# A change to a kernel

A Trainium2 kernel in raw Bass. Each change is traced through the code before it is run; then its result is given, and at the end why.

## The inputs

From the reference program:

~~~python
D_MODEL = 1024
BATCH = 1
SEQ = 256
DEPTH = 2
DEC_BATCH = 8
DEC_SEQ = 1
PAST_LEN = 2048
PAGE_SIZE = 128
N_EVEN = (DEPTH + 1) // 2
N_ODD = DEPTH // 2
ALPHA = (2 * DEPTH) ** 0.25
BETA = (8 * DEPTH) ** -0.25
LN_EPS = 1e-5
MIX_WIDTH = D_MODEL
A_HEADS = 4
A_DK = 128
A_DV = 128
A_WIDTH = A_HEADS * A_DV
A_CHUNK = 64
B_WIDTH = MIX_WIDTH - A_WIDTH
POOL_SIZES = (2, 4, 8, 16)
B_GROUPS = len(POOL_SIZES)
B_GW = B_WIDTH // B_GROUPS
POOL_CTX = max(POOL_SIZES) - 1
IN_A_WIDTH = 2 * A_HEADS * A_DK + 2 * A_WIDTH + B_WIDTH
C_HEADS = 16
C_KV_HEADS = 2
C_GROUP = C_HEADS // C_KV_HEADS
C_HD = 64
WINDOW = 128
C_SCALE = C_HD ** -0.5
IN_C_WIDTH = (C_HEADS + 2 * C_KV_HEADS) * C_HD
N_MEM = 256
M_HEADS = 4
M_HD = D_MODEL // M_HEADS
M_SCALE = M_HD ** -0.5
PEER_HEADS = 8
N_KEYS = 128
N_EXPERTS = N_KEYS * N_KEYS
PEER_DQ = 256
PEER_TOPK = 16
PEER_BLOCK = 128
kernel_name = 'hybrid_hgrn2_pool_swa_peer_step'
F32 = jnp.float32
~~~

The reference program's inputs, by name, type and shape:

~~~text
x_prompt: float32 [1, 256, 1024]
x_sample: float32 [8, 1, 1024]
mem_prompt: float32 [1, 256, 1024]
state_hgrn: float32 [1, 8, 4, 128, 128]
state_pool: float32 [1, 8, 15, 512]
cache_swa_k: float32 [1, 8, 128, 2, 64]
cache_swa_v: float32 [1, 8, 128, 2, 64]
cache_mem_k: float32 [2, 8, 256, 4, 256]
cache_mem_v: float32 [2, 8, 256, 4, 256]
w_in_a: float32 [1, 1024, 2560]
hgrn_gamma: float32 [2, 512]
hgrn_norm_g: float32 [1, 512]
pool_w: float32 [1, 4, 128, 128]
pool_scale: float32 [1, 512]
w_out_a: float32 [1, 1024, 1024]
w_in_c: float32 [1, 1024, 1280]
attn_sinks: float32 [1, 16]
w_out_c: float32 [1, 1024, 1024]
mem_wq: float32 [2, 1024, 1024]
mem_wkv: float32 [2, 1024, 2048]
mem_wo: float32 [2, 1024, 1024]
peer_wq: float32 [2, 1024, 2048]
peer_subkeys: float32 [2, 8, 2, 128, 128]
peer_u: float32 [2, 16384, 1024]
peer_v: float32 [2, 16384, 1024]
ln_g: float32 [2, 3, 1024]
ln_b: float32 [2, 3, 1024]
~~~

## The kernel

This version passes the check below. Parts that the changes do not touch are left out, as marked.

~~~python
from contextlib import ExitStack
import concourse.bass as bass
from concourse import mybir
F32 = mybir.dt.float32
F32R = mybir.dt.float32r
F16 = mybir.dt.float16
U32 = mybir.dt.uint32
ALU = mybir.AluOpType
ACT = mybir.ActivationFunctionType
AX = mybir.AxisListType.X
P = 128
D = 1024
DC = D // P
TP = 256
TS = 8
T = TP + TS
# ... lines 17 to 22 left out
CHUNK = 64
# ... lines 24 to 28 left out
HD = 64
# ... lines 30 to 32 left out
PH = 8
TOPK = 16
NKEYS = 128
LOWEST = -3.0e38
SLOTS = 4
HC = DC // 2
KEYS_LATER = 3
C_ID, C_ONE, C_MEAN, C_HEAD, C_IOTA = (n * P for n in range(5))
# ... lines 41 to 43 left out
C_END = C_BLK + P // BLK
def hybrid_step(nc, io):
# ... lines 46 to 61 stand in the diff
    def __init__(self, nc, io, top):
        self.nc, self.io = nc, io
        self.sb = lambda name, shape, dt=F32, ctx=top: ctx.enter_context(nc.sbuf_tensor(name, shape, dt))
# ... lines 65 to 70 left out
        self.operand = (operand_hi, operand_lo)
# ... lines 72 to 81 left out
        self.u_product = nc.alloc_semaphore("u_half_product_done")
        self.v_split = nc.alloc_semaphore("v_half_slab_split")
# ... lines 84 to 88 left out
        self.count = {"vector": 0, "scalar": 0, "gpsimd": 0}
        self.stores = 0
        self.layer_sems = []
        self.hidden = nc.dram_tensor("decoded_hidden", (P, NKEYS * TS), F32, kind="Internal").ap()
        self.slabs = []
        kinds = {"projection": 0, "u": 0, "v": 0}
        for layer in range(LAYERS):
# ... lines 96 to 112 left out
    ident = property(lambda s: s.const[:, C_ID:C_ID + P])
# ... lines 114 to 116 left out
    iota = property(lambda s: s.const[:, C_IOTA:C_IOTA + P])
# ... lines 118 to 120 left out
    def sem(self, name):
        s = self.nc.alloc_semaphore(name)
        self.layer_sems.append(s)
        return s
    def end_layer(self):
        self.nc.clear_and_free_semaphores(self.layer_sems)
        self.layer_sems = []
        self.nc.all_engine_barrier()
    def link(self, engine, name, instruction, wait=True):
        sem = {"vector": self.vector_done, "scalar": self.scalar_done, "gpsimd": self.gpsimd_done}[name]
# ... lines 131 to 151 left out
    def wait_slab(self, engine, n):
        engine.wait_ge(self.slab_ready[n % SLOTS], 16 * (n // SLOTS + 1))
    def slab(self, n):
        return self.ring[:, n % SLOTS, :].rearrange("p (c m) -> p c m", c=DC)
# ... lines 156 to 158 left out
    def open_attention(self, layer, ctx):
        self.attention_at = (self.nc.sbuf_base + 31) // 32 * 32
        self.q = self.sb(f"query_T{layer}", [P, DC, T], ctx=ctx)
        self.mem_k = self.sb(f"mem_k_T{layer}", [P, DC, NMEM], ctx=ctx)
        self.mem_v = self.sb(f"mem_v{layer}", [P, NMEM // P, D], ctx=ctx)
    def open_caches(self, layer, ctx):
        self.cache = [self.sb(f"cache_k_T{layer}", [P, TS, DC, NMEM], ctx=ctx),
                      self.sb(f"cache_v{layer}", [P, TS, NMEM // P, D], ctx=ctx)]
        self.place_later_operand()
        self.rstd = self.sb(f"reciprocal_deviation{layer}", [P, T], ctx=ctx)
        self.keys_loaded = self.sem(f"cache_k_ready{layer}")
        self.values_loaded = [self.sem(f"cache_v_ready{layer}_{g}") for g in range(2)]
# ... lines 171 to 194 left out
def split_low(step, engine, n, halves):
    nc, k = step.nc, step.split_number[n]
    for g in halves:
        cs = slice(g * HC, (g + 1) * HC)
        engine.wait_ge(step.slab_hi_ready, 2 * k + g + 1)
        (nc.gpsimd if engine is nc.gpsimd else nc.vector).tensor_tensor(
            step.ring_lo[:, n % SLOTS, cs], step.slab(n)[:, cs], step.slab_hi[:, (k + 1) % 2, cs].bitcast(F32),
            ALU.subtract).then_inc(step.slab_lo_ready[g], 1)
def slabs_split(step, pool, n, halves=(0,)):
    for g in halves:
        pool.wait_ge(step.slab_lo_ready[g], step.split_number[n] + 1)
def product(step, pe, n, bank, s_part=None, operand=None, width=T, between=None, s_from=0):
    nc, k = step.nc, step.split_number[n]
    xh, xl = operand or step.operand
    wh, wl = step.slab_hi[:, (k + 1) % 2], step.ring_lo[:, n % SLOTS]
    out = step.ps[:, bank, 0:width]
    for c in range(DC):
        if c % HC == 0:
            pe.wait_ge(step.slab_lo_ready[c // HC], k + 1)
# ... lines 214 to 220 left out
        if between is not None and c == between[0]:
            between[1]()
    last.then_inc(step.product_done, 1)
# ... lines 224 to 231 stand in the diff
        number_slabs(step, self.base, DC + count)
        self.tag = tag = f"{'mixer' if which == 0 else 'cross'}_{layer}"
        self.sub = layer * 3 + which
        part = lambda n, k: room[:, n * T:(n + k) * T]
        self.squares = part(0, DC).rearrange("p (c t) -> p c t", c=DC)
        self.total, self.square_sum, self.minus_mean = part(DC, 1), part(DC + 1, 1), part(DC + 2, 1)
        self.rstd_q = part(DC + 3, 1)
        self.columns = room[:, (DC + 4) * T:(DC + 4) * T + 2 * count].rearrange("p (k w) -> p k w", w=2)
        self.mixed_hi = step.sem(f"mixed_chunk_hi_ready_{tag}")
        self.mixed_lo = step.sem(f"mixed_chunk_split_{tag}")
        self.res = step.sem(f"residual_chunk_ready_{tag}")
        self.added = step.sem(f"residual_chunk_added_{tag}")
        self.scaled_hi = step.sem(f"scaled_chunk_hi_ready_{tag}")
        self.scaled_lo = step.sem(f"scaled_chunk_split_{tag}")
        self.mean = step.sem(f"mean_ready_{tag}")
        self.centred = step.sem(f"centred_chunk_ready_{tag}")
        self.squared = step.sem(f"squared_chunk_ready_{tag}")
        self.summed = step.sem(f"squares_added_{tag}")
        self.var = step.sem(f"variance_ready_{tag}")
        self.std = step.sem(f"deviation_ready_{tag}")
        self.rstd_ready = step.sem(f"reciprocal_ready_{tag}")
        self.cols = step.sem(f"query_scale_shift_columns_copied_{tag}")
# ... lines 254 to 260 stand in the diff
        return self.step.ln[:, self.sub, 1, j:j + 1]
    def tensor(self, pe, late=None):
        step, nc = self.step, self.step.nc
        mean, var = step.ps[:, MEAN_BANK, 0:T], step.ps[:, VAR_BANK, 0:T]
        later = (step.later[:, 0], step.later[:, 1])
        def mean_product():
            pe.wait_ge(self.added, DC - 2)
            nc.tensor.matmul(mean, step.mean_d, self.total, start=True, stop=False)
            pe.wait_ge(self.res, DC)
            nc.tensor.matmul(mean, step.mean_d, step.x[:, DC - 1, :], start=False, stop=True).then_inc(self.mean, 1)
        for j in range(DC):
            if j >= 3:
                pe.wait_ge(self.res, j - 2)
# ... lines 274 to 279 stand in the diff
            product(step, pe, self.query + k, self.bank(k), self.scaled_lo if k == 0 else None, later, TX,
                    (3, mean_product) if k == 0 else None)
            if k == 1:
                for j in range(DC):
# ... lines 284 to 290 stand in the diff
            split_high(step, act, self.base)
        for c in range(self.chunks, DC):
            nc.scalar.activation(hi[:, c, :], step.mixed[:, c, :], ACT.Copy).then_inc(self.mixed_hi, 1)
# ... lines 294 to 297 left out
        for j in range(DC):
            split_high(step, act, self.base + j + 2)
            act.wait_ge(self.res, j + 1)
            nc.scalar.activation(step.later[:, 0, j, 0:T], step.x[:, j, :], ACT.Identity,
                                 scale=self.g(j)).then_inc(self.scaled_hi, 1)
# ... lines 303 to 305 left out
        def columns(k):
            act.wait_ge(step.product_done, step.product_count(self.query + k))
            nc.scalar.activation(self.columns[:, k, :], step.ps[:, self.bank(k), T:TX], ACT.Copy,
                                 scale=scale).then_inc(self.cols, 1)
        def shift(k):
            act.wait_ge(self.corrected, k + 1)
            nc.scalar.activation(result(k), result(k), ACT.Identity, bias=self.columns[:, k, 1:2]).then_inc(self.shifted, 1)
# ... lines 313 to 324 left out
        for n in range(6, self.count):
            split_high(step, act, self.query + n)
            columns(n - 2)
            while done < self.corrected_before(n - 1):
                shift(done)
# ... lines 330 to 335 stand in the diff
            done += 1
    @staticmethod
    def corrected_before(n):
        return 2 if n < 6 else min(2 * (n - 4), n - 2)
    def vector(self, dve, result, scale, after, ready=None):
        step, nc = self.step, self.step.nc
        hi, lo = step.operand
        for c in range(self.chunks, DC):
            dve.wait_ge(self.mixed_hi, c + 1 - self.chunks)
            nc.vector.tensor_tensor(lo[:, c, :], step.mixed[:, c, :], hi[:, c, :].bitcast(F32),
                                    ALU.subtract).then_inc(self.mixed_lo, 1)
            if c == self.chunks + HC - 1 and not self.split:
                split_low(step, dve, self.base, (1,))
        dve.wait_ge(self.mixed_hi, DC + 1 - self.chunks)
# ... lines 350 to 402 left out
    def gpsimd(self, pool):
        step, nc = self.step, self.step.nc
        x = step.x
        for j in range(DC + self.count):
# ... lines 407 to 409 left out
            if 1 <= c < DC - 1:
                pool.wait_ge(self.res, c + 1)
# ... lines 412 to 415 left out
        slabs_split(step, pool, self.query + self.count - 1)
# ... lines 417 to 423 stand in the diff
    NR = P // MH
    NQ = 2 * PH
    first = Fold(step, layer, 0, DC, cv[:].rearrange("p b m d -> p (b m d)"), 2, CHUNKS_AHEAD if layer % 2 else 0)
    step.used += 2 * DC
    at = lambda name, shape, offset, dt=F32: nc.alloc_sbuf_tensor_at(name + L, shape, dt, offset=step.attention_at + offset)
    step.big = at("expert_activations", [P, NKEYS, T], 0)
    flat = step.big[:].rearrange("p n t -> p (n t)")
    end = NKEYS * T
    qT = flat[:, end - NQ * T:].rearrange("p (k t) -> p k t", t=T)
    keys = flat[:, end - NQ * T - 8192:end - NQ * T - 8192 + NQ * P]
# ... lines 434 to 441 stand in the diff
    nothing = lambda n: None
    query = lambda k: step.q[:, k, :]
    peer_query = lambda k: qT[:, k, :]
# ... lines 445 to 451 stand in the diff
        pt = room[:, (1 - two) * D:(2 - two) * D].rearrange("p (a b t) -> p a b t", a=2, b=2)
        sm = step.sb("cross_small" + L, [P, 2, 2, 2], ctx=c1)
        ss = step.sb("cross_sample_p" + L, [P, NMEM], ctx=c1)
        ssm = step.sb("cross_sample_small" + L, [P, 2], ctx=c1)
# ... lines 456 to 477 left out
        s_dh = step.sem("cross_sample_output_hi_ready" + L)
# ... lines 479 to 484 stand in the diff
        @block.sync
        def _(sp):
# ... lines 487 to 493 left out
            for b in LATE_VALUES:
                if b == 0:
                    sp.wait_ge(first.shifted, DC)
                step.load_values(sp, layer, b, 1)
            for j in range(DC + NQ):
                step.load_until(sp, second.base + j + 1 + SLOTS)
                if j == DC:
# ... lines 501 to 506 stand in the diff
            pool.wait_ge(first.rstd_ready, 3)
# ... lines 508 to 512 left out
                                        step.ln[:, layer * 3, 1, j:j + 1], ALU.mult, ALU.add).then_inc(s_xg, 1)
            pool.wait_ge(s_zero, 1)
# ... lines 515 to 521 stand in the diff
                pe.wait_ge(first.shifted, 2 * h + 2)
                pe.wait_ge(first.read, 3 + h)
                if h >= 2:
                    pe.wait_ge(s_e, h - 1)
                for t in range(2):
                    for c in range(2):
                        last = nc.tensor.matmul(score_bank(h)[:, t * NMEM:(t + 1) * NMEM],
                                                step.q[:, 2 * h + c, t * P:(t + 1) * P], step.mem_k[:, 2 * h + c, :],
                                                start=(c == 0), stop=(c == 1))
                last.then_inc(s_s, 1)
# ... lines 532 to 615 left out
        def _(act):
# ... lines 617 to 662 left out
            def normed(n):
                j = n - 1
                if 0 <= j < DC:
                    act.wait_ge(s_x, j + 1)
                    nc.scalar.activation(step.x[:, j, :], step.x[:, j, :], ACT.Identity, scale=second.g(j),
                                         bias=second.b(j)).then_inc(s_n, 1)
# ... lines 669 to 675 stand in the diff
            link = lambda ins, wait=True: step.link(dve, "vector", ins, wait)
# ... lines 677 to 689 left out
            def head_low(h):
                dve.wait_ge(s_oh, h + 1)
                nc.vector.tensor_tensor(lo[:, 2 * h:2 * h + 2, 0:TP], value_bank(h).rearrange("p (d t) -> p d t", d=2),
                                        hi[:, 2 * h:2 * h + 2, 0:TP].bitcast(F32), ALU.subtract).then_inc(s_ol, 1)
# ... lines 694 to 714 left out
            nc.vector.tensor_copy(decoded(hi), turned).then_inc(s_dh, 1)
            dve.wait_ge(s_dh, 1)
            nc.vector.tensor_tensor(decoded(lo), turned, decoded(hi).bitcast(F32), ALU.subtract).then_inc(s_ol, 1)
            head_low(3)
            split_low(step, dve, second.base + 1, (1,))
            def scaled_and_low(n):
                if n < DC:
                    nc.vector.tensor_tensor(step.x[:, n, :], step.x[:, n, :], rstd_second, ALU.mult).then_inc(s_x, 1)
# ... lines 723 to 733 stand in the diff
        self.values_T = None
        self.read = step.sem(f"memory_chunk_copied{layer}")
        self.copied = step.sem(f"memory_value_chunk_copied{layer}")
        self.turned = step.sem(f"memory_value_chunk_transposed{layer}")
    def bank(self, k):
        return self.step.ps[:, self.bank_of + k % 2, :]
    def product(self, pe, k):
        if k >= 2:
            pe.wait_ge(self.read, k - 1)
# ... lines 743 to 753 left out
        step, nc = self.step, self.step.nc
# ... lines 755 to 762 left out
        step, nc = self.step, self.step.nc
# ... lines 764 to 767 left out
def hgrn_pool_mixer(step, layer):
    nc, io, ps = step.nc, step.io, step.ps
    H4 = HEADS_A
    NP, NS = H4 * TP, H4 * TS
    base = step.used
    with ExitStack() as ctx:
# ... lines 774 to 796 left out
        rows = sb("sample_value_key_rows", [NS, 2, P])
# ... lines 798 to 800 left out
        NB = 3
# ... lines 802 to 831 left out
        def operand(dve, i):
# ... lines 833 to 1043 left out
        base = step.used
# ... lines 1045 to 1407 left out
CHUNKS_AHEAD = 6
def window_mixer(step, layer):
    nc, io, ps = step.nc, step.io, step.ps
    base = step.used
    with ExitStack() as ctx:
# ... lines 1413 to 1479 left out
        base = step.used
        with ExitStack() as c1, nc.Block("window_prompt", no_gpsimd_drain=True) as block:
            NB = 3
            sc = sb("scores", [P, NB, 3 * P], c1)
# ... lines 1484 to 1557 left out
                def scores(h):
                    e, j, kv = h % 2, h // 2, h // (HEADS_C // KV)
                    rows = slice(e * HD, (e + 1) * HD)
                    if h >= 2:
                        pe.wait_ge(s_mk, h - 1)
                    nc.tensor.matmul(ps[:, h % 2, 0:P], step.q[rows, j, 0:P], kT[rows, kv, 0:P], start=True, stop=True)
                    nc.tensor.matmul(ps[:, h % 2, P:3 * P], step.q[rows, j, P:TP], kT[rows, kv, 0:TP], start=True,
                                     stop=True).then_inc(s_s, 1)
# ... lines 1566 to 1631 left out
            def _(dve):
# ... lines 1633 to 1654 left out
                def head_out(h):
                    e = h % 2
                    rows = slice(e * HD, (e + 1) * HD)
                    dve.wait_ge(s_o, h + 1)
                    nc.vector.tensor_copy(step.mixed[rows, h // 2, 0:TP], ps[rows, 4 + h % 2, 0:TP]).then_inc(s_oc, 1)
                def sample(h):
# ... lines 1661 to 1669 left out
                    elif h == SAMPLE_AT[3]:
# ... lines 1671 to 1673 left out
                        for e in range(2):
                            rows = slice(e * HD, (e + 1) * HD)
# ... lines 1676 to 1695 left out
            def _(act):
# ... lines 1697 to 1747 left out
                            chunk_high(c)
                memory.copy_transposed(act, 2 * DC - 1)
# ... lines 1750 to 1756 stand in the diff
        step.sb("room_of_expert_activations" + L, [P, NKEYS, T], ctx=ctx)
        big = step.big
        rows = step.sb("decoded_expert_rows" + L, [P, 2, TOPK // 2], U32, ctx=ctx)
        gates = step.sb("decoded_gates" + L, [P, TOPK // 2], ctx=ctx)
        ahead = tuple(step.sb(name + L, shape, F32R, ctx=ctx) for name, shape in
                      (("first_w_hi", [P, TP]), ("first_w_lo", [P, TP])))
        address = (nc.sbuf_base + 31) // 32 * 32
        ahead += (nc.alloc_sbuf_tensor_at("u_hi" + L, [P, 4, HC, P], F32R, offset=address),)
        flat = big[:].rearrange("p n t -> p (n t)")
# ... lines 1766 to 1773 stand in the diff
GATE_SCALE = 2.0 ** 14
# ... lines 1775 to 1777 left out
def groups_before(n):
# ... lines 1779 to 1789 stand in the diff
    gelu_part = step.squares[:, 3:5, 0:TP]
    at = 2 * PH * P
    def take(n, dt=F32):
        nonlocal at
        at += n
        v = scratch[:, at - n:at]
        return v if dt == F32 else v.bitcast(dt)
    padded = take(2 * PH * 32).rearrange("p (k n) -> p k n", n=32)
# ... lines 1798 to 1804 stand in the diff
        pick_s = step.sb("decoded_selections" + L, [P, 3, TOPK], ctx=c1)
        row_f = step.sb("decoded_rows_float" + L, [P, 2, TOPK], ctx=c1)
        token_of = step.sb("decoded_token" + L, [P, TS], ctx=c1)[:]
        rows = step.sb("one_hot_gates" + L, [P, NB, PIECES, GROUP, P], F16, ctx=c1)
        gate16 = step.sb("gates_half" + L, [P, TP], F16, ctx=c1)
        gate_parts = step.squares[:, 5:7].rearrange("p c t -> p (c t)")[:, 0:PIECES * TP].rearrange("p (w t) -> p w t", w=PIECES)
        den = step.sb("gate_sums" + L, [P, 3, PH], ctx=c1)
# ... lines 1812 to 1818 stand in the diff
        s_pad = step.sem("decoded_queries_placed" + L)
# ... lines 1820 to 1830 left out
        s_wm = step.sem("activations_gated" + L)
# ... lines 1832 to 1837 left out
        half_done = lambda n, g: 2 * (ub + n) + g + 1
        @block.sync
        def _(sp):
            with sp.Fori(1, NKEYS // SLOTS) as i:
                for s in range(SLOTS):
                    sp.wait_ge(step.u_product, half_done(SLOTS * i + s - SLOTS, 1))
# ... lines 1844 to 1846 left out
        def ready(i):
# ... lines 1848 to 1861 stand in the diff
        @block.tensor
        def _(pe):
            def scores(t):
                a, b = TILES[t]
                if t:
# ... lines 1867 to 1872 stand in the diff
                last.then_inc(s_sc, 1)
            def decoded_scores():
                pe.wait_ge(s_sr, 2)
                pe.wait_ge(s_pad, 1)
                for q in range(2):
                    for m in range(4):
                        for group in range(4):
                            k = 2 * (4 * (group % 2) + m) + q
                            last = nc.tensor.matmul(ps[32 * group:32 * group + 32, 2, q * P:(q + 1) * P], padded[:, k, :],
# ... lines 1882 to 1897 stand in the diff
            def transposes(t):
# ... lines 1899 to 1904 left out
            def gates(g):
# ... lines 1906 to 1910 left out
                for k in range(GROUP):
                    for w in range(PIECES):
# ... lines 1913 to 1922 stand in the diff
                elif t == 2:
                    decoded_scores()
                with pe.Fori(first // SLOTS, end // SLOTS) as i:
                    for s in range(SLOTS):
                        up(i, s, False)
            for n in range(PLAIN, NKEYS):
# ... lines 1929 to 1932 left out
                for g in groups_after(n):
# ... lines 1934 to 1944 stand in the diff
                act.wait_ge(step.u_product, half_done(SLOTS * i + s, 1))
                nc.scalar.activation(big[:, SLOTS * i + s, :], ps[:, s % 2, 0:T], ACT.Gelu_apprx_tanh).then_inc(s_g, 1)
            def gelu_in_parts(n):
                gated = GROUP * groups_before(n)
# ... lines 1949 to 1952 left out
                act.wait_ge(step.u_product, half_done(n, 1))
                if kth >= 2:
                    act.wait_ge(s_wm, kth - 1)
                nc.scalar.activation(gelu_part[:, kth % 2, 0:gated], bank[:, 0:gated], ACT.Gelu_apprx_tanh)
                nc.scalar.activation(big[:, n, gated:T], bank[:, gated:T], ACT.Gelu_apprx_tanh).then_inc(s_g, 1)
            def store_gates(n, g):
                act.wait_ge(s_gp, g + 1)
                nc.scalar.activation(big[:, n + 1:NKEYS, g * GROUP:(g + 1) * GROUP],
                                     ps[:, 2 + g % GBANKS, :].rearrange("p (k n) -> p n k", k=GROUP)[:, n + 1:NKEYS, :],
                                     ACT.Copy, scale=1.0 / GATE_SCALE).then_inc(s_gc, 1)
            def one_hot_columns(g):
# ... lines 1964 to 1969 left out
                act.wait_ge(s_ab, g // 2 + 1)
# ... lines 1971 to 1979 stand in the diff
                    high(*ahead, 0)
                    gelu(i, s)
                    high(*ahead, 1)
# ... lines 1983 to 2006 left out
        def _(dve):
# ... lines 2008 to 2015 left out
            part = take(PH * TOPK, U32).rearrange("p (h n) -> p h n", h=PH)
            partf = take(PH * TOPK).rearrange("p (h n) -> p h n", h=PH)
            cand2 = rest.rearrange("p k n -> p (k n)").rearrange("p (h n) -> p h n", h=PH)
            def route(t, heads, score, chosen):
                NQ, H = 2 * heads, slice(0, heads)
# ... lines 2021 to 2059 left out
                for half, (op, by) in enumerate(((ALU.logical_shift_right, 4), (ALU.bitwise_and, TOPK - 1))):
# ... lines 2061 to 2064 left out
                    link(nc.vector.tensor_tensor(eq, partf[:, H].rearrange("p h n -> p (h n)").unsqueeze(2).to_broadcast(wide),
                                                 iota[:, 0:TOPK].unsqueeze(1).to_broadcast(wide), ALU.is_equal))
                    e4 = cand[:, H].rearrange("p h (k a) -> p h k a", k=TOPK)
                    link(nc.vector.tensor_tensor(e4, e4, idxf[:, H, half, :].unsqueeze(2).to_broadcast(shape), ALU.mult))
# ... lines 2069 to 2074 stand in the diff
            last.then_inc(s_pad, 1)
            for t in range(2):
                route(t, PH, lambda k: ps[:, 2 + k // 4, (k % 4) * P:(k % 4 + 1) * P], lambda w: pick[:, t, w, :])
# ... lines 2078 to 2135 left out
            for n in range(PLAIN, NKEYS):
                gated = GROUP * groups_before(n)
                if gated:
                    dve.wait_ge(s_g, n + 1)
                    nc.vector.tensor_tensor(big[:, n, 0:gated], gelu_part[:, (n - FIRST_GATED) % 2, 0:gated],
                                            big[:, n, 0:gated], ALU.mult).then_inc(s_wm, 1)
# ... lines 2142 to 2147 left out
                if n == NKEYS - 2:
                    dve.wait_ge(s_wh, 1)
                    nc.vector.tensor_tensor(wl[:], big[:, 0, 0:TP], wh[:].bitcast(F32), ALU.subtract)
                    for g in range(2):
                        dve.wait_ge(s_vh, g + 1)
# ... lines 2153 to 2161 stand in the diff
    vb = step.slabs[base][1]
    HALF = D // 2
    NG = TOPK // 2
    NB = 4
    room = step.squares[:].rearrange("p c t -> p (c t)")
# ... lines 2167 to 2171 left out
    small = lambda t: (room[:, 2048 + 20 * t:2060 + 20 * t], room[:, 2060 + 20 * t:2062 + 20 * t],
                       room[:, 2062 + 20 * t:2063 + 20 * t], room[:, 2063 + 20 * t:2064 + 20 * t])
    flat = big[:].rearrange("p n t -> p (n t)")
    z = [flat[:, 0:D], flat[:, D:2 * D], flat[0:TS, 2 * D:3 * D]]
# ... lines 2176 to 2182 stand in the diff
        first_hi = ahead[2][:, 0:2].rearrange("p b c m -> p (b c m)")
        first_lo = step.ring_lo[:, base % SLOTS].rearrange("p c m -> p (c m)")
        wh = step.sb("w_hi" + L, [P, 2, TP], F32R, ctx=c1)
        wl = step.sb("w_lo" + L, [P, 2, TP], F32R, ctx=c1)
        s_hi = step.sem("v_hi_ready" + L)
# ... lines 2188 to 2210 left out
        def _(sp):
# ... lines 2212 to 2214 left out
            with sp.Fori(1, NKEYS // SLOTS) as i:
                for s in range(SLOTS):
                    sp.wait_ge(step.v_split, 2 * (vb + SLOTS * i + s + 1 - SLOTS))
                    sp.dma_start(step.ring[:, s, :], io["v"][layer * P + SLOTS * i + s]).then_inc(step.slab_ready[s], 16)
            step.loaded = base + NKEYS
            step.load_until(sp, base + NKEYS + SLOTS)
# ... lines 2221 to 2226 stand in the diff
            v_rows = io["v"].rearrange("n p d -> (n p) d")
# ... lines 2228 to 2233 stand in the diff
            fetch(0)
            pool.wait_ge(s_out, 16)
            for j in range(NG):
                nc.gpsimd.indirect_dma_start(hidden[:, j:j + 1], None, hidden_of,
                                             bass.IndirectOffsetOnAxis(row_index[:, 1, j:j + 1], 0)).then_inc(s_hid, 16)
# ... lines 2239 to 2243 left out
        def _(act):
            def high(i, s, first):
                n = SLOTS * i + s
                act.wait_ge(step.slab_ready[s], 16 * (base // SLOTS + 1) + 16 * i)
                for g in range(2):
                    if not (first and s < 2):
                        act.wait_ge(s_y, 2 * n + g - 3)
                    if g:
                        nc.scalar.activation(wh[:, s % 2, :], big[:, n, 0:TP], ACT.Copy).then_inc(s_wh, 1)
                    nc.scalar.activation(hi[:, (2 * s + g) % 4, :], step.ring[:, s, g * HALF:(g + 1) * HALF],
                                         ACT.Copy).then_inc(s_hi, 1)
# ... lines 2255 to 2260 stand in the diff
                    act.wait_ge(s_val, NG // NB)
                    for g in range(2):
# ... lines 2263 to 2278 left out
        def _(dve):
            def low(i, s):
                n = SLOTS * i + s
                for g in range(2):
# ... lines 2283 to 2287 left out
                    buf = (2 * s + g) % 4
                    nc.vector.tensor_tensor(lo[:, buf, :], step.ring[:, s, g * HALF:(g + 1) * HALF],
                                            hi[:, buf, :].bitcast(F32), ALU.subtract).then_inc(step.v_split, 1)
            for n in range(1, UNROLLED):
# ... lines 2292 to 2316 left out
                if n == UNROLLED - 1:
                    dve.wait_ge(s_std, 1)
                    link(nc.vector.reciprocal(std, std))
                    nc.vector.tensor_scalar(z[2], z[2], mv[:, 0:1], std, ALU.subtract, ALU.mult).then_inc(norm.decoded, 1)
# ... lines 2321 to 2325 left out
        def _(pe):
            def down(i, s, first, final):
                n = SLOTS * i + s
                b = s % 2
                if not first:
                    pe.wait_ge(s_wl, n)
                for g in range(2):
# ... lines 2333 to 2338 stand in the diff
                        v_hi, v_lo, w_hi, w_lo = hi[:, buf, :], lo[:, buf, :], wh[:, b, :], wl[:, b, :]
# ... lines 2340 to 2380 left out
            for t in range(2):
                for n in (NKEYS - 2, NKEYS - 1):
# ... lines 2383 to 2385 left out
                    for g in range(2):
                        if t == 0:
                            pe.wait_ge(step.v_split, 2 * (vb + n) + g + 1)
                        buf = (2 * n + g) % 4
# ... lines 2390 to 2398 left out
class TokenNorm:
    FIRST_BANK = 4
    def __init__(self, step, layer, z, small, next_slab):
        self.step, self.layer, self.z, self.small, self.next_slab = step, layer, z, small, next_slab
        self.sub = layer * 3 + 2
        HALF = D // 2
        self.halves = [slice(g * HALF, (g + 1) * HALF) for g in range(2)]
        L = f"_{layer}"
        if next_slab is not None:
            number_slabs(step, next_slab, 1)
        self.tile_done = step.sem("down_tile_half_ready" + L)
        self.decoded = step.sem("decoded_output_normed" + L)
        self.sums = step.sem("residual_half_ready" + L)
        self.var = step.sem("token_variance_ready" + L)
        self.std = step.sem("token_deviation_ready" + L)
        self.shift = step.sem("token_shift_ready" + L)
        self.normed_a = step.sem("token_half_normed_scalar" + L)
        self.normed_v = step.sem("token_half_normed_vector" + L)
        self.turned = step.sem("normed_chunk_transposed" + L)
        self.xv = step.sem("x_chunk_ready_vector" + L)
        self.xa = step.sem("x_chunk_ready_scalar" + L)
        self.hi_a = step.sem("x_chunk_hi_ready_scalar" + L)
        self.hi_v = step.sem("x_chunk_hi_ready_vector" + L)
        self.lo_p = step.sem("x_chunk_lo_ready_gpsimd" + L)
        self.lo_v = step.sem("x_chunk_lo_ready_vector" + L)
    def bank(self, j):
        return self.step.ps[:, (self.FIRST_BANK + j) % 8, 0:T]
# ... lines 2426 to 2430 left out
        step = self.step
# ... lines 2432 to 2436 left out
    def vector(self, dve):
        step, nc, z = self.step, self.step.nc, self.z
        xh, xl = step.operand
# ... lines 2440 to 2483 left out
        step, nc, z = self.step, self.step.nc, self.z
# ... lines 2485 to 2509 left out
        xh, xl = step.operand
# ... lines 2511 to 2523 left out
    def scalar(self, act):
        step, nc, z = self.step, self.step.nc, self.z
        xh, xl = step.operand
        def deviation(t):
            stats, mv, std, shift = self.small(t)
            act.wait_ge(self.var, t + 1)
            nc.scalar.activation(std, mv[:, 1:2], ACT.Sqrt, bias=step.eps).then_inc(self.std, 1)
        def normed(t, halves):
            stats, mv, std, shift = self.small(t)
            act.wait_ge(self.shift, t + 1)
            for g in halves:
                half = z[t][:, self.halves[g]]
                nc.scalar.activation(half, half, ACT.Identity, scale=std, bias=shift).then_inc(self.normed_a, 1)
        nc.scalar.preload_act_table(ACT.Sqrt)
        if self.next_slab is not None:
            split_high(step, act, self.next_slab)
        deviation(0)
        normed(0, range(2))
        deviation(1)
        normed(1, (1,))
        for c in range(DC // 2):
            j = 2 * c
            act.wait_ge(self.turned, j + 1)
            nc.scalar.activation(step.x[:, j, :], self.bank(j), ACT.Identity, scale=self.g(j), bias=self.b(j)).then_inc(self.xa, 1)
            if self.next_slab is not None:
                act.wait_ge(self.xv, c + 1)
                nc.scalar.activation(xh[:, j + 1, :], step.x[:, j + 1, :], ACT.Copy).then_inc(self.hi_a, 1)
    def gpsimd(self, pool):
        step, nc = self.step, self.step.nc
        xh, xl = step.operand
# ... lines 2554 to 2592 left out
def kernel(**inputs):
# ... lines 2594 to 2616 left out
    part = [w[:, i * 512:(i + 1) * 512] for i in (0, 1, 3, 2, 4)]
    first = (part, [wc[:, :nq]] + dup)
    outs = (a["w_out_a"][0], a["w_out_c"][0])
    cols = []
    for layer in range(LAYERS):
# ... lines 2622 to 2639 left out
    io = {k: nc.dram_tensor(f"in_{k}", v.shape, F32, kind="ExternalInput").ap() for k, v in arrays.items()}
    for k, shape in _OUTS.items():
        io[k] = nc.dram_tensor(f"out_{k}", shape, F32, kind="ExternalOutput").ap()
# ... lines 2643 to 2660 left out
~~~

## The check

Each version is built for the chip and then run in the instruction-level simulator with its race detector on. The run must end, and the outputs must be finite and agree with the reference within bounds. A version can fail by a data race, a semaphore race, a deadlock, NaN or inf, wrong values, a read of memory that it has not written, or a refusal by the build. The simulator fills memory that was never written with NaN and refuses most reads of bytes that still belong to an earlier tile. The race detector takes semaphore waits and drains, with what follows from them, as order. Queue order serves between TensorE's matmuls and transposes, except in the row-tile case below; on another engine it does not order a compute instruction's write after an earlier compute instruction's read, whatever the distance. It also counts as data races, when nothing orders them, two engines on one PSUM bank and 32-partition quadrant, reads included; two matmuls from different row tiles of one tiling mode into one bank and quadrant; and two Pool instructions in which different Q7 cores both read or both write the same 16 partitions, the cores being counted from each operand's start partition. A wait on an engine's compute instruction covers its earlier compute instructions. Most reads of SBUF or PSUM bytes last written under another tensor's name are refused, padding included.

## Change 1, to the kernel above

~~~diff
--- before.py
+++ after.py
@@ -46,16 +46,18 @@
     with ExitStack() as top:
         step = Step(nc, io, top)
         for layer in range(LAYERS):
-            with ExitStack() as attn:
-                step.open_attention(layer, attn)
-                if layer == 0:
-                    hgrn_pool_mixer(step, layer)
-                else:
-                    window_mixer(step, layer)
-                step.mixer_sems, step.layer_sems = step.layer_sems, []
-                step.open_caches(layer, attn)
-                keys_ready = attention_to_peer_query(step, layer)
-            peer(step, layer, keys_ready)
+            with ExitStack() as body:
+                with ExitStack() as attn:
+                    step.open_attention(layer, attn)
+                    if layer == 0:
+                        hgrn_pool_mixer(step, layer)
+                    else:
+                        window_mixer(step, layer)
+                    step.mixer_sems, step.layer_sems = step.layer_sems, []
+                    step.open_caches(layer, attn)
+                    block = body.enter_context(nc.Block(f"attention_to_experts_{layer}", no_gpsimd_drain=True))
+                    query = attention_to_peer_query(step, layer, block)
+                peer(step, layer, block, query)
             step.end_layer()
         step.store_result()
 class Step:
@@ -224,8 +226,8 @@
 QUERY_BANKS = 6
 MEAN_BANK, VAR_BANK = 6, 7
 class Fold:
-    def __init__(self, step, layer, which, count, room, split=0, chunks=0, operand=None):
-        self.operand = operand or step.operand
+    def __init__(self, step, layer, which, count, room, split=0, chunks=0, operand=None, first_bank=3):
+        self.operand, self.first_bank = operand or step.operand, first_bank
         self.step, self.layer, self.which, self.count, self.split, self.chunks = step, layer, which, count, split, chunks
         self.base = step.used
         self.query = self.base + DC
@@ -254,7 +256,8 @@
         self.read = step.sem(f"query_chunk_read_{tag}")
         self.corrected = step.sem(f"query_chunk_corrected_{tag}")
         self.shifted = step.sem(f"query_chunk_shifted_{tag}")
-    bank = staticmethod(lambda k: (k + 3) % QUERY_BANKS)
+    def bank(self, k):
+        return (k + self.first_bank) % QUERY_BANKS
     def g(self, j):
         return self.step.ln[:, self.sub, 0, j:j + 1]
     def b(self, j):
@@ -274,6 +277,8 @@
             product(step, pe, self.base + j, j % 3, self.mixed_lo if j == 0 and self.chunks < DC else None, self.operand,
                     between=late if j == 0 else None, s_from=self.chunks)
         for k in range(self.count):
+            if k == 0 and self.first_bank < 3:
+                pe.wait_ge(self.res, DC - 3 + self.first_bank - 1)
             if k >= QUERY_BANKS:
                 pe.wait_ge(self.cols, k - QUERY_BANKS + 1)
                 pe.wait_ge(self.read, k - QUERY_BANKS + 1)
@@ -284,7 +289,7 @@
                     pe.wait_ge(self.squared, j + 1)
                     last = nc.tensor.matmul(var, step.mean_d, self.squares[:, j, :], start=(j == 0), stop=(j == DC - 1))
                 last.then_inc(self.var, 1)
-    def scalar(self, act, result, scale, after):
+    def scalar(self, act, result, scale, after, before_last=None):
         step, nc = self.step, self.step.nc
         hi = step.operand[0]
         if not self.split:
@@ -330,6 +335,8 @@
                 done += 1
             after(n - 6)
         columns(self.count - 2)
+        if before_last is not None:
+            before_last()
         columns(self.count - 1)
         while done < self.count:
             shift(done)
@@ -417,7 +424,7 @@
 EARLY_VALUES = (2, 3, 4)
 LATE_VALUES = (5, 6, 7, 0, 1)
 VALUE_ORDER = EARLY_VALUES + LATE_VALUES
-def attention_to_peer_query(step, layer):
+def attention_to_peer_query(step, layer, block):
     nc, io, ps = step.nc, step.io, step.ps
     L = f"_{layer}"
     ck, cv = step.cache
@@ -434,8 +441,9 @@
     keys_at = (2 * DC * T - DC * T + 2 * DC * NMEM) * 4
     hi = at("cross_operand_hi", [P, DC, T], keys_at, F32R)
     lo = step.operand[1]
-    second = Fold(step, layer, 1, NQ, flat, 2, DC, (hi, lo))
+    second = Fold(step, layer, 1, NQ, flat, 2, DC, (hi, lo), 2)
     step.used += DC + NQ
+    first_u_hi = at("first_u_hi", [P, 4, HC, P], 40 * T * 4, F32R)
     rstd_first, rstd_second = step.rstd, flat[:, 16 * T:17 * T]
     xh, xl = step.operand
     scale = MHD ** -0.5
@@ -445,7 +453,7 @@
     keys_ready = step.sem("subkeys_ready" + L)
     own = step.own[:, 0:TS * MH * 2 * NR]
     own_row = bass.AP(step.own, 0, [step.own[:].ap[0], [MH * 2 * NR + 1, TS], [2 * NR, MH], [NR, 2]])
-    with ExitStack() as c1, nc.Block("attention_to_query" + L, no_gpsimd_drain=True) as block:
+    with ExitStack() as c1:
         room = step.squares[:].rearrange("p c t -> p (c t)")[:, 0:2 * D]
         two = (step.split_number[second.base] + 1) % 2
         pr = room[:, two * D:(two + 1) * D].rearrange("p (a b m) -> p a b m", a=2, b=2)
@@ -479,6 +487,7 @@
         s_x = step.sem("x_chunk_scaled" + L)
         s_n = step.sem("x_chunk_normed" + L)
         s_xh = step.sem("x_chunk_hi_ready" + L)
+        s_xl = step.sem("x_chunk_split" + L)
         score_bank = lambda h: ps[:, (5, 0)[h % 2], :]
         turn_bank = lambda h: ps[:, (1, 2)[h % 2], :]
         value_bank = lambda h: ps[:, (3, 4)[h % 2], :]
@@ -501,6 +510,7 @@
                     sp.dma_start(keys, io["subkeys"][layer]).then_inc(keys_ready, 16)
         @block.gpsimd
         def _(pool):
+            nc.clear_and_free_semaphores(step.mixer_sems)
             first.gpsimd(pool)
             pool.wait_ge(step.product_done, step.product_count(first.base + DC - 1))
             nc.gpsimd.memset(own, 0.0).then_inc(s_zero, 1)
@@ -515,7 +525,7 @@
             split_low(step, pool, second.base, (0,))
             split_low(step, pool, second.base + 1, (0,))
             second.gpsimd(pool)
-            nc.clear_and_free_semaphores(step.mixer_sems)
+        s_hi = step.sem("u_hi_ready" + L)
         @block.tensor
         def _(pe):
             def scores(h):
@@ -669,7 +679,13 @@
                     act.wait_ge(s_n, j + 1)
                     nc.scalar.activation(xh[:, j, :], step.x[:, j, :], ACT.Copy).then_inc(s_xh, 1)
             step.rstd = rstd_second
-            second.scalar(act, peer_query, 1.0, normed)
+            def first_u_high():
+                for n in range(2):
+                    step.wait_slab(act, second.query + NQ + n)
+                    for g in range(2):
+                        nc.scalar.activation(first_u_hi[:, 2 * n + g], step.slab(second.query + NQ + n)[:, g * HC:(g + 1) * HC],
+                                             ACT.Copy).then_inc(s_hi, 1)
+            second.scalar(act, peer_query, 1.0, normed, first_u_high)
             step.rstd = rstd_first
         @block.vector
         def _(dve):
@@ -723,11 +739,12 @@
                 j = n - 2
                 if 0 <= j < DC:
                     dve.wait_ge(s_xh, j + 1)
-                    nc.vector.tensor_tensor(xl[:, j, :], step.x[:, j, :], xh[:, j, :].bitcast(F32), ALU.subtract)
+                    nc.vector.tensor_tensor(xl[:, j, :], step.x[:, j, :], xh[:, j, :].bitcast(F32),
+                                            ALU.subtract).then_inc(s_xl, 1)
             step.rstd = rstd_second
             second.vector(dve, peer_query, 1.0, scaled_and_low, s_xg)
             step.rstd = rstd_first
-    return keys_ready
+    return second, keys_ready, s_xl, s_hi, first_u_hi
 class MemoryProducts:
     def __init__(self, step, layer, base, mem, bank):
         self.step, self.base, self.mem, self.bank_of = step, base, mem, bank
@@ -1750,7 +1767,7 @@
                 head_copy(HEADS_C - 1)
         step.used += 16
 TILES = ((0, P), (P, TP))
-def peer(step, layer, keys_ready):
+def peer(step, layer, block, query):
     nc, io, ps = step.nc, step.io, step.ps
     L = f"_{layer}"
     with ExitStack() as ctx:
@@ -1766,8 +1783,8 @@
         end = NKEYS * T
         qT = flat[:, end - 2 * PH * T:].rearrange("p (k t) -> p k t", t=T)
         scratch = flat[:, end - 2 * PH * T - 8192:end - 2 * PH * T]
-        peer_up(step, layer, big, qT, scratch, keys_ready, rows, gates, ahead)
-        peer_down(step, layer, big, rows, gates, ahead)
+        read, gated = peer_up(step, layer, block, big, qT, scratch, query, rows, gates, ahead)
+        peer_down(step, layer, block, big, rows, gates, ahead, read, gated)
 PLAIN = 48
 GROUP = 4
 PIECES = 2
@@ -1779,11 +1796,12 @@
     return min(GROUPS, max(0, (n - FIRST_GROUPS) * GROUPS // (LAST_GROUPS - FIRST_GROUPS)))
 def groups_after(n):
     return range(groups_before(n), groups_before(n + 1))
-def peer_up(step, layer, big, qT, scratch, keys_ready, row_index, row_gate, ahead):
+def peer_up(step, layer, block, big, qT, scratch, query_part, row_index, row_gate, ahead):
     nc, io, ps = step.nc, step.io, step.ps
     L = f"_{layer}"
     base = step.used
     ub = step.slabs[base][1]
+    query, keys_ready, s_xl, s_hi, first_hi = query_part
     keys = scratch[:, 0:2 * PH * P].rearrange("p (k n) -> p k n", n=P)
     xh, xl = step.operand
     selT = step.squares[:, 0:3, 0:TP]
@@ -1798,7 +1816,7 @@
     NB = 3
     GBANKS = 5
     iota = ps[:, 7, 0:P]
-    with ExitStack() as c1, nc.Block("peer_up" + L, no_gpsimd_drain=True) as block:
+    with ExitStack() as c1:
         step.sb("room_of_u_hi" + L, [P, 4, HC, P], ctx=c1)
         hi = ahead[2]
         pick = step.sb("selections" + L, [P, 3, 3, P], ctx=c1)
@@ -1812,7 +1830,6 @@
         late = pick[:].rearrange("p a b n -> p (a b n)")
         cols = late[:, 0:NB * GROUP * P // 2].bitcast(F16).rearrange("p (b k n) -> p b k n", b=NB, k=GROUP)
         s_iota = step.sem("iota_in_bank" + L)
-        s_hi = step.sem("u_hi_ready" + L)
         s_g = step.sem("up_product_read" + L)
         s_sc = step.sem("routing_scores_ready" + L)
         s_sr = step.sem("routing_scores_read" + L)
@@ -1848,14 +1865,17 @@
             return 16 * (base // SLOTS + 1) + 16 * i
         @block.gpsimd
         def _(pool):
-            def split(i, s):
+            def split(i, s, first=False):
                 for g in range(2):
                     pool.wait_ge(s_hi, 2 * (SLOTS * i + s) + g + 1)
                     buf = (2 * s + g) % 4
+                    part = first_hi if first and s < 2 else hi
                     nc.gpsimd.tensor_tensor(step.ring_lo[:, s, g * HC:(g + 1) * HC, :],
-                                            step.slab(s)[:, g * HC:(g + 1) * HC, :], hi[:, buf].bitcast(F32),
+                                            step.slab(s)[:, g * HC:(g + 1) * HC, :], part[:, buf].bitcast(F32),
                                             ALU.subtract).then_inc(step.u_split, 1)
-            with pool.Fori(0, NKEYS // SLOTS) as i:
+            for s in range(SLOTS):
+                split(0, s, True)
+            with pool.Fori(1, NKEYS // SLOTS) as i:
                 for s in range(SLOTS):
                     split(i, s)
             pool.wait_ge(step.u_split, 2 * (ub + NKEYS))
@@ -1867,6 +1887,7 @@
                     pe.wait_ge(s_sr, t)
                 else:
                     pe.wait_ge(keys_ready, 16)
+                    pe.wait_ge(query.shifted, 2 * PH)
                 for k in range(2 * PH):
                     last = nc.tensor.matmul(ps[0:b - a, 2 + k // 4, (k % 4) * P:(k % 4 + 1) * P], qT[:, k, a:b], keys[:, k, :],
                                             start=True, stop=True)
@@ -1882,16 +1903,21 @@
                                                     keys[:, k, :], start=(m == 0), stop=(m == 3))
                 last.then_inc(s_sc, 1)
             def up(i, s, first):
-                if not (first and s < 2):
+                if first and s < 2:
+                    pe.wait_ge(query.cols, 11 + s)
+                    pe.wait_ge(query.read, 11 + s)
+                    pe.wait_ge(s_xl, DC)
+                else:
                     pe.wait_ge(s_g, SLOTS * i + s - 1)
+                part = first_hi if first and s < 2 else hi
                 bank = ps[:, s % 2, 0:T]
                 for g in range(2):
                     pe.wait_ge(step.u_split, 2 * (ub + SLOTS * i + s) + g + 1)
                     buf = (2 * s + g) % 4
                     for k in range(HC):
                         c = g * HC + k
-                        nc.tensor.matmul(bank, hi[:, buf, k, :], xh[:, c, :], start=(c == 0), stop=False)
-                        nc.tensor.matmul(bank, hi[:, buf, k, :], xl[:, c, :], start=False, stop=False)
+                        nc.tensor.matmul(bank, part[:, buf, k, :], xh[:, c, :], start=(c == 0), stop=False)
+                        nc.tensor.matmul(bank, part[:, buf, k, :], xl[:, c, :], start=False, stop=False)
                         last = nc.tensor.matmul(bank, step.ring_lo[:, s, c, :], xh[:, c, :], start=False,
                                                 stop=(c == DC - 1))
                     last.then_inc(step.u_product, 1)
@@ -1913,10 +1939,11 @@
                         last = nc.tensor.matmul(ps[:, 2 + g % GBANKS, k * P:(k + 1) * P], rows[:, g % NB, w, k, :],
                                                 cols[:, g % NB, k, :], start=(w == 0), stop=(w == PIECES - 1))
                 last.then_inc(s_gp, 1)
-            scores(0)
-            nc.tensor.matmul(iota, step.ident, step.iota, start=True, stop=True).then_inc(s_iota, 1)
             for s in range(SLOTS):
                 up(0, s, True)
+                if s == 1:
+                    scores(0)
+                    nc.tensor.matmul(iota, step.ident, step.iota, start=True, stop=True).then_inc(s_iota, 1)
             for t, (first, end) in enumerate(((SLOTS, 8), (8, 28), (28, PLAIN))):
                 if t == 1:
                     scores(1)
@@ -1934,11 +1961,10 @@
                     gates(g)
         @block.scalar
         def _(act):
-            def high(i, s, g, first=False):
+            def high(i, s, g):
                 if g == 0:
                     act.wait_ge(step.slab_ready[s], ready(i))
-                if not first:
-                    act.wait_ge(step.u_product, half_done(SLOTS * i + s - 2, g))
+                act.wait_ge(step.u_product, half_done(SLOTS * i + s - 2, g))
                 buf = (2 * s + g) % 4
                 nc.scalar.activation(hi[:, buf], step.slab(s)[:, g * HC:(g + 1) * HC, :], ACT.Copy).then_inc(s_hi, 1)
             def gelu(i, s):
@@ -1971,9 +1997,6 @@
                 nc.scalar.activation(cols[:, g % NB], cols[:, g % NB], ACT.Relu, scale=-1.0,
                                      bias=step.ones[:, 0:1]).then_inc(s_c, 1)
             nc.scalar.preload_act_table(ACT.Gelu_apprx_tanh)
-            for s in range(2):
-                for g in range(2):
-                    high(0, s, g, first=True)
             with act.Fori(0, PLAIN // SLOTS) as i:
                 for s in range(SLOTS):
                     ahead = (i, s + 2) if s < 2 else (i + 1, s - 2)
@@ -2069,6 +2092,7 @@
                     link(nc.vector.reduce_sum(chosen(half), eq, axis=AX))
                 nc.vector.tensor_copy(partf[:, 0, 0:1], part[:, 0, 0:1]).then_inc(s_rt, 1)
             link(nc.vector.memset(padded, 0.0))
+            dve.wait_ge(query.shifted, 2 * PH)
             for h in range(PH):
                 last = nc.vector.tensor_copy(padded[:, 2 * h:2 * h + 2, (h % 4) * TS:(h % 4 + 1) * TS],
                                              qT[:, 2 * h:2 * h + 2, TP:T])
@@ -2153,9 +2177,10 @@
                         nc.vector.tensor_tensor(step.ring_lo[:, v_slot, chunks_of(g), :], step.slab(v_slot)[:, chunks_of(g), :],
                                                 hi[:, g].bitcast(F32), ALU.subtract).then_inc(step.v_split, 1)
     step.used += NKEYS
+    return s_g, s_wm
 FIRST_GATED = next(n for n in range(NKEYS) if groups_before(n))
 OWN_AT, VALUES_AT, SUM_FROM, UNROLLED = 10, (12, 18), 22, 32
-def peer_down(step, layer, big, row_index, row_gate, ahead):
+def peer_down(step, layer, block, big, row_index, row_gate, ahead, s_read, s_gated):
     nc, io, ps = step.nc, step.io, step.ps
     L = f"_{layer}"
     base = step.used
@@ -2176,7 +2201,7 @@
     FREED = -(-3 * D // T)
     TOKENS_AT = (13, 16, 19, 21, 23, 25)
     norm = TokenNorm(step, layer, z, small, base + NKEYS if layer + 1 < LAYERS else None)
-    with ExitStack() as c1, nc.Block("peer_down" + L, no_gpsimd_drain=True) as block:
+    with ExitStack() as c1:
         hi, lo = (part[:].rearrange("p c t -> p (c t)")[:, 0:4 * HALF].rearrange("p (b f) -> p b f", b=4)
                   for part in step.operand)
         got = step.sb("gathered_rows" + L, [P, NB, D], ctx=c1)
@@ -2221,6 +2246,7 @@
             norm.sync(sp)
         @block.gpsimd
         def _(pool):
+            pool.wait_ge(step.v_split, 2 * vb + 2)
             nc.gpsimd.memset(own, 0.0).then_inc(s_zero, 1)
             pool.wait_ge(s_zero, 1)
             hidden_of = step.hidden.rearrange("p (n o) -> (p n) o", o=1)
@@ -2228,6 +2254,7 @@
             def fetch(j):
                 nc.gpsimd.indirect_dma_start(got[:, j % NB, :], None, v_rows,
                                              bass.IndirectOffsetOnAxis(row_index[:, 0, j:j + 1], 0)).then_inc(s_got[j % NB], 16)
+            pool.wait_ge(step.u_product, 2 * (step.slabs[base - 1][1] + 1))
             for j in range(1, NB):
                 fetch(j)
             pool.wait_ge(s_y, 2)
@@ -2255,6 +2282,8 @@
             for n in range(1, UNROLLED):
                 high(n // SLOTS, n % SLOTS, n < SLOTS)
                 if n == 1:
+                    act.wait_ge(s_gated, NKEYS - FIRST_GATED)
+                    act.wait_ge(s_read, NKEYS)
                     nc.scalar.activation(dense.rearrange("p (n t) -> p n t", t=TS), big[:, :, TP:T],
                                          ACT.Copy).then_inc(s_dense, 1)
                 if n == SUM_FROM:
@@ -2333,6 +2362,7 @@
                     pe.wait_ge(step.v_split, 2 * (vb + n) + g + 1)
                     buf = (2 * s + g) % 4
                     if first:
+                        pe.wait_ge(s_read, NKEYS - 1 + g)
                         half = slice(g * HALF, (g + 1) * HALF)
                         v_hi, v_lo, w_hi, w_lo = first_hi[:, half], first_lo[:, half], ahead[0][:], ahead[1][:]
                     else:
~~~

### Trace

1. Hunks in order.
- `hybrid_step`: one Block spans attention, up and down of a layer. The block-end barriers between those parts go; SBUF of `attn` and `c1` is still freed between them.
- `Fold`: `first_bank`, `bank` as a method, a new wait on `res`, and the hook `before_last` in `scalar`.
- `attention_to_peer_query`: the second Fold uses first bank 2. `first_u_hi` is placed at byte 40·T·4 of `big`. The mixer-semaphore clear moves to the start of the Pool stream, `s_hi` is allocated after it, `s_xl` is new, and `first_u_high` runs on the scalar engine.
- `peer_up`: Pool peels i=0 of its split loop; PE gets waits on `query.cols`, `query.read`, `s_xl` and `query.shifted`; `scores(0)` and the iota matmul move after `up(0,1)`; the scalar prologue goes; the vector engine waits on `query.shifted`.
- `peer_down`: Pool waits on `v_split` and `u_product`; the scalar engine waits on `s_gated` and `s_read`; PE waits on `s_read`.

2. Second Fold banks. `(k + 2) % 6` gives k=0→2, 1→3, 2→4, 3→5, 4→0, 5→1, 10→0, 11→1, 12..15→2..5. Base products use `j % 3`, so bank 2 was last filled by j=5. Could k=0 overwrite it unread? The new wait is `DC - 3 + 2 - 1` = 6, the count for chunk 5, matching the passing `wait_ge(self.res, j - 2)` convention. Banks 0 and 1 come at k=4 and 5, after `mean_product` has waited `res` 8 inside k=0. Closed.

3. `up(0,0)` writes bank 0, last query k=10: waits cols 11, read 11. `up(0,1)` writes bank 1, k=11: waits 12 and 12. Both readers are covered. `scores(0)` writes banks 2 to 5, used by k=12..15. `query.shifted` 16 means the scalar shift waited `corrected` 16, and the scalar engine's column reads are earlier on that engine. The iota goes to bank 7, the variance bank, after the same wait. Closed.

4. Operands of the first two ups. `s_xl` reaches 8 after the vector engine waited `s_xh` 8, so xh and xl are both written. `part` is `first_hi` for s<2. Pool waits `s_hi` 2s+g+1 (1 to 4, from `first_u_high`) and PE waits `u_split`, so the written handle is the one read. From s=2 both use `hi`: `high(0,2,·)` raises `s_hi` to 5 and 6 into buffers 0 and 1 after `u_product` for slab 0. Closed.

5. Could `first_u_high` block itself? It stands after `columns(14)`, with `split_high` for slab 15 already issued at n=15. It waits for slabs query+16 and +17, whose slots held query slabs 12 and 13, and product 14 is done. SP's last `load_until` reaches `second.base + 28`, four past the 24 folded slabs, so both slabs are fetched. PE product 15 needs cols 10, which is past. No cycle.

6. Bytes of `first_u_hi`: 42240 to 50432 from `attention_at`. q, mem_k and mem_v take 8448+8192+8192 = 24832, so cache_k is 24832 to 90368. The cross operand `hi` is 24832 to 33280. `flat` temporaries end at 17T, byte 17952. Keys start at 21376·4 = 85504. None overlaps. Cache_k itself was consumed before query products could exist. `step.later`, which product 15 still reads, is placed by left-out lines. The gelus of rows 40 to 47 overwrite these bytes only long after `up(0,1)`. Remaining question: only `later`.

7. Early gelus. Rows 0 and 1 of `big` cover the second Fold's squares chunks 0 and 1, read by variance matmuls at k=1, earlier on PE than the `u_product` that gelu waits for. Rows 8 to 16 hold sums, columns and rstd; `up(0,2)` follows `scores(0)`, which waited `shifted` 16, and rstd is last read before `s_xl` 8. Closed.

8. Pool writes `ring_lo` slots 0 and 1 after `s_hi`, hence after product 14; those slots served products 12 and 13. Slots 2 and 3 need `s_hi` 5 and up, which follow `u_product`, so PE has finished 14 and 15. The vector `memset(padded)` comes after its own bank-15 read, so PE has ended the queries by then. Closed.

9. The clear at Pool's start. Does attention still use a mixer semaphore? `step.layer_sems` is swapped before `open_caches`, so its load semaphores and all Fold ones are new. The mixer's own blocks end before this Block. Reused numbers such as `s_hi` are first incremented after chains through `first.gpsimd` (`added` → PE mean → query products → scalar engine), which stand after the clear. SP's later waits follow `u_product`. Whether an unwaited increment survives from the mixer lies in left-out lines.

10. Peer_down reuses peer_up's room. `got` occupies u_hi's address: 4 buffers of 4096 bytes, buffer 0 over `first_hi`, buffer 1 over u_hi buffers 2 and 3, the rest over `pick`, `pick_s`, `row_f`, `token_of` and the one-hot rows. `fetch(1..3)` waits for all `u_product`, so the last up (buffers 2 and 3) is done, and gates are earlier on PE: `store_gates` writes rows n+1 onward, so groups end before row 127. `v_split` 2vb+2 covers the vector engine's routing writes of `row_index`. `fetch(0)` keeps its `s_y` wait. Closed.

11. Is `high(1)` reading `big[:,1]` before its gating, since the `s_gated` wait stands below it? The scalar engine's own gelu of row 127 waited `s_wm` ≥ kth−1, which covers vector work through row 125, including group gating issued earlier. The writes to `step.operand` follow that gelu's wait on the last `u_product`, so PE has finished with xh. `dense` reads every row after `s_gated` in full and `s_read` 128. Closed, granted that the left-out group gating ends by row 125.

12. `down` for slab 0 waits `s_read` 127 for g=0 and 128 for g=1, i.e. gelu of row 126 (bank 0) and of row 127 (bank 1). The output bank expression is left out; the waits fit a bank that goes by g, such as banks g and 2+g. Were g=0 to touch bank 1, gelu of row 127 would collide. Banks 2 and 3 had gate readers, covered by `v_split` and `s_read`.

13. Pool's `memset(own)` follows `v_split` 2vb+2, where the vector engine has waited for gelu 126. Of `peer_up`'s compute, only the last up, row 127's gelu and its gating may still run. They touch u_hi 2 and 3, both halves of `step.operand`, `ring_lo` slot 3, bank 1, squares 3 and 4 and `big`. The place of `own` is left out, so this cannot be tested.

14. Weighing: every crossing of the two removed barriers that the printed lines show has a wait of the right count, and no cycle appears. The riskiest new access is the bank-0/1 write by `up` ahead of the last queries, closed by `pe.wait_ge(query.cols, 11 + s)` and `query.read`. What remains is possible data races in unseen placements (`later`, `own`, the down banks). The forecast is a pass.

Verdict before the run: it passes the check (chance of passing: 77 in 100).

### Result

The version passed the check. It also gave the right result on a Trainium2 chip.

## Why change 1 passed

A near version failed with a data race:

~~~text
RaceCondition: Single-core race (core 0)
WRITE(gathered_rows_0) without proper synchronization with prior op READ(u_hi_0_4694) which is PE instruction #5823, but this WRITE is only synchronized with PE instructions through #5821. The current op is SDMA packets on SWDGE queue 0 (qPoolDynamic) engines 0,1,2,3,4,5,6,7,8,9,10,11,12,13,14,15 (#13 on engine 0).
Prior Instruction I-8250 :  PE Matmult out=[dt.float32@banks_set+512:[[4096, 128], [1, 264]]] in=[dt.float32r@operand_lo_51_set:[[2112, 128], [1, 264]], dt.float32r@u_hi_0_4694_set+1024:[[2048, 128], [1, 128]]] start_tensor_calc=False stop_tensor_calc=False tile_size=(128, 128) tile_position=(0, 0) 
[cut]
~~~

From that version to this one:

~~~diff
--- before.py
+++ after.py
@@ -2255,4 +2255,5 @@
                 nc.gpsimd.indirect_dma_start(got[:, j % NB, :], None, v_rows,
                                              bass.IndirectOffsetOnAxis(row_index[:, 0, j:j + 1], 0)).then_inc(s_got[j % NB], 16)
+            pool.wait_ge(step.u_product, 2 * (step.slabs[base - 1][1] + 1))
             for j in range(1, NB):
                 fetch(j)
~~~

The easiest place to break is `fetch(1)` to `fetch(3)`. Removing the block boundary between up and down lets Pool reach them while PE still works on the last row. `got` takes the room of `u_hi`; its buffer 1 covers `u_hi` halves 2 and 3, the ones row 127 reads. The line that holds is `pool.wait_ge(step.u_product, 2 * (step.slabs[base - 1][1] + 1))`: slab `base - 1` is row 127, so the count covers both its halves.

The near version lacks exactly that line. Pool then had only `pool.wait_ge(step.v_split, 2 * vb + 2)`. The vector engine increments it inside row 126's turn, after waiting for row 126's gelu, which orders PE through row 126. The message fits: the write to `gathered_rows_0` is ordered through PE #5821, while #5823 reads `u_hi` at +1024 (half 2) with `operand_lo` into bank 1, an odd row. The write is likely `fetch(1)`, since buffer 1 starts at element 1024. In the kernel before the change, the end of the `peer_up` block stood between them. The rule, a DMA write needs an order after an earlier engine read, comes from the message. The Trainium skill's architecture overview agrees: engines run in parallel and only semaphores order them.

The trace in hindsight. The forecast was right. Step 10 decided it: it placed `got` over `u_hi` and named the wait on all `u_product` before `fetch(1..3)`. Step 13 correctly noted that `v_split` leaves the last up running, which is what the near version's message shows. Steps 6, 9, 12 and 13 left open the place of `later`, surviving mixer increments, the down banks and the place of `own`. Step 11 rested on an unseen group gating and an unseen `kth`. The pass settles these for the checker. The chip run gave the right result, though one such run does not prove the order of every access.

To carry over. When the block boundary between two phases is removed and the second phase reuses the first's SBUF, check that each early DMA write is ordered after the last reader by waits or drains, for example by a wait on the count of that reader or of a later compute instruction of its engine. A semaphore raised by another engine may cover only the row before.
